# Rework of the expert loop: the scatter matmuls deferred into the next expert's turn, and the give and hid transposes reordered on PE and VectorE

A Trainium2 kernel in raw Bass, reviewed for correctness before it was run.

## The reference

~~~python
import math
import jax, jax.numpy as jnp
from jax import lax
import numpy as np
D_MODEL = 1024
BATCH = 1
SEQ = 256
DEPTH = 2
HEAD_DIM = 64
A_HEADS = D_MODEL // (4 * HEAD_DIM)
A_VDIM = 2 * HEAD_DIM
B_HEADS = D_MODEL // (2 * HEAD_DIM)
C_HEADS = D_MODEL // HEAD_DIM
Q_BLOCK = 128
N_GROUPS = 4
EXPERTS_PER_GROUP = 4
N_EXPERTS = N_GROUPS * EXPERTS_PER_GROUP
TOP_K = 2
D_EXPERT = D_MODEL
MOE_BLOCK = 128
EPS = 1e-6
N_EVEN = (DEPTH + 1) // 2
N_ODD = DEPTH // 2
kernel_name = 'hybrid_diff_stickbreak_fox_hmoe'
def rms_norm(x, g):
    xf = x.astype(jnp.float32)
    y = xf * lax.rsqrt(jnp.mean(xf * xf, axis=-1, keepdims=True) + EPS)
    return (y * g.astype(jnp.float32)).astype(x.dtype)
def to_heads(x, n, d):
    b, s, _ = x.shape
    return x.reshape(b, s, n, d).transpose(0, 2, 1, 3)
def from_heads(x):
    b, h, s, d = x.shape
    return x.transpose(0, 2, 1, 3).reshape(b, s, h * d)
def to_blocks(x):
    b, h, s = x.shape[:3]
    y = x.reshape((b, h, s // Q_BLOCK, Q_BLOCK) + x.shape[3:])
    return jnp.moveaxis(y, 2, 0)
def from_blocks(y):
    y = jnp.moveaxis(y, 0, 2)
    b, h, nb, q = y.shape[:4]
    return y.reshape((b, h, nb * q) + y.shape[4:])
def alibi_slopes(n):
    return np.array([2.0 ** (-8.0 * (i + 1) / n) for i in range(n)], dtype=np.float32)
def diff_attention(q1, q2, k1, k2, v, lam):
    s_len = q1.shape[2]
    scale = HEAD_DIM ** -0.5
    kpos = jnp.arange(s_len)
    slopes = jnp.asarray(alibi_slopes(A_HEADS))
    def block(args):
        qb1, qb2, i = args
        tpos = i * Q_BLOCK + jnp.arange(Q_BLOCK)
        dist = (tpos[:, None] - kpos[None, :]).astype(jnp.float32)
        causal = dist >= 0
        bias = -slopes[:, None, None] * dist
        def probs(qb, k):
            sc = jnp.einsum('bhqd,bhkd->bhqk', qb, k).astype(jnp.float32) * scale + bias
            return jax.nn.softmax(jnp.where(causal, sc, -jnp.inf), axis=-1)
        p = probs(qb1, k1) - lam * probs(qb2, k2)
        return jnp.einsum('bhqk,bhkd->bhqd', p.astype(v.dtype), v)
    nb = s_len // Q_BLOCK
    out = lax.map(block, (to_blocks(q1), to_blocks(q2), jnp.arange(nb)))
    return from_blocks(out)
def stick_breaking_attention(q, k, v):
    s_len = q.shape[2]
    scale = HEAD_DIM ** -0.5
    kpos = jnp.arange(s_len)
    def block(args):
        qb, i = args
        tpos = i * Q_BLOCK + jnp.arange(Q_BLOCK)
        before = tpos[:, None] > kpos[None, :]
        z = jnp.einsum('bhqd,bhkd->bhqk', qb, k).astype(jnp.float32) * scale
        log_beta = jax.nn.log_sigmoid(z)
        log_keep = jnp.where(before, jax.nn.log_sigmoid(-z), 0.0)
        acc = lax.cumsum(log_keep, axis=3, reverse=True) - log_keep
        w = jnp.where(before, jnp.exp(log_beta + acc), 0.0)
        return jnp.einsum('bhqk,bhkd->bhqd', w.astype(v.dtype), v)
    nb = s_len // Q_BLOCK
    out = lax.map(block, (to_blocks(q), jnp.arange(nb)))
    return from_blocks(out)
def forgetting_attention(q, k, v, cum_logf):
    s_len = q.shape[2]
    scale = HEAD_DIM ** -0.5
    kpos = jnp.arange(s_len)
    def block(args):
        qb, fb, i = args
        tpos = i * Q_BLOCK + jnp.arange(Q_BLOCK)
        causal = tpos[:, None] >= kpos[None, :]
        sc = jnp.einsum('bhqd,bhkd->bhqk', qb, k).astype(jnp.float32) * scale
        sc = sc + (fb[..., :, None] - cum_logf[..., None, :])
        p = jax.nn.softmax(jnp.where(causal, sc, -jnp.inf), axis=-1)
        return jnp.einsum('bhqk,bhkd->bhqd', p.astype(v.dtype), v)
    nb = s_len // Q_BLOCK
    out = lax.map(block, (to_blocks(q), to_blocks(cum_logf), jnp.arange(nb)))
    return from_blocks(out)
def even_mixer(h, w_in, q_gain, k_gain, lam_q1, lam_k1, lam_q2, lam_k2, subln_g, w_out, layer):
    b, s, _ = h.shape
    qa = A_HEADS * 2 * HEAD_DIM
    va = A_HEADS * A_VDIM
    qb = B_HEADS * HEAD_DIM
    cuts = list(np.cumsum([qa, qa, va, qb, qb]))
    proj = h @ w_in
    a_q, a_k, a_v, b_q, b_k, b_v = jnp.split(proj, cuts, axis=-1)
    a_q = rms_norm(a_q.reshape(b, s, A_HEADS, 2, HEAD_DIM), q_gain)
    a_k = rms_norm(a_k.reshape(b, s, A_HEADS, 2, HEAD_DIM), k_gain)
    q1 = a_q[..., 0, :].transpose(0, 2, 1, 3)
    q2 = a_q[..., 1, :].transpose(0, 2, 1, 3)
    k1 = a_k[..., 0, :].transpose(0, 2, 1, 3)
    k2 = a_k[..., 1, :].transpose(0, 2, 1, 3)
    lam_init = 0.8 - 0.6 * math.exp(-0.3 * layer)
    f32 = jnp.float32
    lam = (jnp.exp(jnp.sum(lam_q1.astype(f32) * lam_k1.astype(f32)))
           - jnp.exp(jnp.sum(lam_q2.astype(f32) * lam_k2.astype(f32))) + lam_init)
    o_a = diff_attention(q1, q2, k1, k2, to_heads(a_v, A_HEADS, A_VDIM), lam)
    o_a = rms_norm(o_a, subln_g) * (1.0 - lam_init)
    o_b = stick_breaking_attention(to_heads(b_q, B_HEADS, HEAD_DIM),
                                   to_heads(b_k, B_HEADS, HEAD_DIM),
                                   to_heads(b_v, B_HEADS, HEAD_DIM))
    o = jnp.concatenate([from_heads(o_a), from_heads(o_b)], axis=-1)
    return o @ w_out
def odd_mixer(h, w_in, b_f, q_gain, k_gain, w_out):
    b, s, _ = h.shape
    w = C_HEADS * HEAD_DIM
    proj = h @ w_in
    q, k, v, f = jnp.split(proj, [w, 2 * w, 3 * w], axis=-1)
    q = rms_norm(q.reshape(b, s, C_HEADS, HEAD_DIM), q_gain).transpose(0, 2, 1, 3)
    k = rms_norm(k.reshape(b, s, C_HEADS, HEAD_DIM), k_gain).transpose(0, 2, 1, 3)
    v = to_heads(v, C_HEADS, HEAD_DIM)
    log_f = jax.nn.log_sigmoid(f.astype(jnp.float32) + b_f.astype(jnp.float32))
    cum = jnp.cumsum(log_f, axis=1).transpose(0, 2, 1)
    o = forgetting_attention(q, k, v, cum)
    return from_heads(o) @ w_out
def hier_moe(h, w_group, b_group, w_router, b_router, w_gate, w_up, w_down):
    b, s, d = h.shape
    xt = h.reshape(-1, d)
    n = xt.shape[0]
    f32 = jnp.float32
    g_logits = (xt @ w_group).astype(f32) + b_group.astype(f32)
    g_probs = jax.nn.softmax(g_logits, axis=-1)
    g_idx = jnp.argmax(g_logits, axis=-1).astype(jnp.int32)
    g_w = jnp.take_along_axis(g_probs, g_idx[:, None], axis=1)
    e_logits = ((xt @ w_router).astype(f32) + b_router.astype(f32)).reshape(n, N_GROUPS, EXPERTS_PER_GROUP)
    e_in = jnp.take_along_axis(e_logits, g_idx[:, None, None], axis=1)[:, 0]
    top_v, top_i = lax.top_k(e_in, TOP_K)
    top_w = jax.nn.softmax(top_v, axis=-1) * g_w
    expert = g_idx[:, None] * EXPERTS_PER_GROUP + top_i.astype(jnp.int32)
    nk = n * TOP_K
    e_flat = expert.reshape(-1)
    w_flat = top_w.reshape(-1)
    tok_flat = jnp.arange(nk, dtype=jnp.int32) // TOP_K
    order = jnp.argsort(e_flat)
    e_sorted = e_flat[order]
    counts = jnp.bincount(e_flat, length=N_EXPERTS)
    starts = jnp.cumsum(counts) - counts
    padded = (counts + MOE_BLOCK - 1) // MOE_BLOCK * MOE_BLOCK
    pad_ends = jnp.cumsum(padded)
    pad_starts = pad_ends - padded
    dest = pad_starts[e_sorted] + jnp.arange(nk) - starts[e_sorted]
    n_blocks = -(-nk // MOE_BLOCK) + N_EXPERTS
    p = n_blocks * MOE_BLOCK
    tok_buf = jnp.zeros((p,), jnp.int32).at[dest].set(tok_flat[order])
    w_buf = jnp.zeros((p,), f32).at[dest].set(w_flat[order])
    x_buf = xt[tok_buf].reshape(n_blocks, MOE_BLOCK, d)
    blk_e = jnp.searchsorted(pad_ends, jnp.arange(n_blocks) * MOE_BLOCK, side='right')
    blk_e = jnp.minimum(blk_e, N_EXPERTS - 1)
    def expert_block(args):
        xb, e = args
        return (jax.nn.silu(xb @ w_gate[e]) * (xb @ w_up[e])) @ w_down[e]
    y_buf = lax.map(expert_block, (x_buf, blk_e)).reshape(p, d)
    y_buf = y_buf * w_buf[:, None].astype(y_buf.dtype)
    out = jax.ops.segment_sum(y_buf, tok_buf, num_segments=n)
    return out.reshape(b, s, d).astype(h.dtype)
def setup_inputs(seed: int = 0) -> dict:
    key = jax.random.key(seed)
    ks = iter(jax.random.split(key, 32))
    nrm = lambda shape, scale: jax.random.normal(next(ks), shape, jnp.float32) * scale
    gain = lambda shape: 1.0 + nrm(shape, 0.02)
    d = D_MODEL
    return {
        'x': nrm((BATCH, SEQ, d), 1.0),
        'norm_mix_g': gain((DEPTH, d)),
        'norm_ffn_g': gain((DEPTH, d)),
        'ab_w_in': nrm((N_EVEN, d, 3 * d), d ** -0.5),
        'a_q_gain': gain((N_EVEN, HEAD_DIM)),
        'a_k_gain': gain((N_EVEN, HEAD_DIM)),
        'a_lam_q1': nrm((N_EVEN, HEAD_DIM), 0.1),
        'a_lam_k1': nrm((N_EVEN, HEAD_DIM), 0.1),
        'a_lam_q2': nrm((N_EVEN, HEAD_DIM), 0.1),
        'a_lam_k2': nrm((N_EVEN, HEAD_DIM), 0.1),
        'a_subln_g': gain((N_EVEN, A_VDIM)),
        'ab_w_out': nrm((N_EVEN, d, d), d ** -0.5),
        'c_w_in': nrm((N_ODD, d, 3 * d + C_HEADS), d ** -0.5),
        'c_b_f': jax.random.uniform(next(ks), (N_ODD, C_HEADS), jnp.float32, 2.0, 5.0),
        'c_q_gain': gain((N_ODD, HEAD_DIM)),
        'c_k_gain': gain((N_ODD, HEAD_DIM)),
        'c_w_out': nrm((N_ODD, d, d), d ** -0.5),
        'moe_w_group': nrm((DEPTH, d, N_GROUPS), d ** -0.5),
        'moe_b_group': nrm((DEPTH, N_GROUPS), 0.01),
        'moe_w_router': nrm((DEPTH, d, N_EXPERTS), d ** -0.5),
        'moe_b_router': nrm((DEPTH, N_EXPERTS), 0.01),
        'moe_w_gate': nrm((DEPTH, N_EXPERTS, d, D_EXPERT), d ** -0.5),
        'moe_w_up': nrm((DEPTH, N_EXPERTS, d, D_EXPERT), d ** -0.5),
        'moe_w_down': nrm((DEPTH, N_EXPERTS, D_EXPERT, d), D_EXPERT ** -0.5),
    }
def reference(x, norm_mix_g, norm_ffn_g, ab_w_in, a_q_gain, a_k_gain, a_lam_q1, a_lam_k1,
              a_lam_q2, a_lam_k2, a_subln_g, ab_w_out, c_w_in, c_b_f, c_q_gain, c_k_gain,
              c_w_out, moe_w_group, moe_b_group, moe_w_router, moe_b_router, moe_w_gate,
              moe_w_up, moe_w_down):
    for layer in range(DEPTH):
        i = layer // 2
        h = rms_norm(x, norm_mix_g[layer])
        if layer % 2 == 0:
            mix = even_mixer(h, ab_w_in[i], a_q_gain[i], a_k_gain[i], a_lam_q1[i], a_lam_k1[i],
                             a_lam_q2[i], a_lam_k2[i], a_subln_g[i], ab_w_out[i], layer)
        else:
            mix = odd_mixer(h, c_w_in[i], c_b_f[i], c_q_gain[i], c_k_gain[i], c_w_out[i])
        x = x + mix
        h = rms_norm(x, norm_ffn_g[layer])
        x = x + hier_moe(h, moe_w_group[layer], moe_b_group[layer], moe_w_router[layer],
                         moe_b_router[layer], moe_w_gate[layer], moe_w_up[layer], moe_w_down[layer])
    return x
_drawn_inputs = setup_inputs
def setup_inputs(seed=0):
    import zlib
    import numpy as np
    out = dict(_drawn_inputs(seed))
    spreads = {}
    factors = {'a_lam_k2': 3.506,
     'c_q_gain': 8.0,
     'c_k_gain': 5.213,
     'moe_b_group': 4.358,
     'moe_b_router': 5.781}
    for name, (base, spread) in spreads.items():
        noise = np.random.default_rng([zlib.crc32(name.encode()), seed]).standard_normal(out[name].shape)
        drawn = base * np.exp(spread * noise) if base else spread * noise
        out[name] = __import__('jax').numpy.asarray(drawn.astype(out[name].dtype))
    for name, factor in factors.items():
        out[name] = (out[name] * factor).astype(out[name].dtype)
    return out
~~~

## The kernel before

This version passed the check below.

Parts that the change does not touch are left out, as marked.

~~~python
import math
from contextlib import ExitStack
import concourse.bass as bass
from concourse import mybir
F32 = mybir.dt.float32
F32R = mybir.dt.float32r
BF16 = mybir.dt.bfloat16
I32 = mybir.dt.int32
ALU = mybir.AluOpType
ACT = mybir.ActivationFunctionType
AX_X = mybir.AxisListType.X
P = 128
D = 1024
T = 256
NT = T // P
NC = D // P
HALF = D // 2
SUB = NC // 2
COLS = 512
UNITS = 6
UNIT = SUB * D
HD = 64
A_HEADS, B_HEADS, C_HEADS = 4, 8, 16
JOBS = 8
N_GROUPS, PER_GROUP = 4, 4
N_EXPERTS = N_GROUPS * PER_GROUP
NR = N_GROUPS + N_EXPERTS
RING = 8
QUAD = 4
LAPS = QUAD * UNITS // RING
SLOTS = 64
ROUNDS = T // SLOTS
EPS = 1e-6
NEG = -1e30
SW = 3 * P
LAYERS = 2
LAM_INIT = 0.8 - 0.6 * math.exp(-0.3 * 0)
STEPS = 2 * UNITS
SCALE = HD ** -0.5
EVEN_UNITS = [("norm", 0), ("norm", 4), ("v", 0), ("scaled", 8), ("plain", 12), ("v", HALF)]
ODD_UNITS = [("norm", 0), ("norm", 4), ("norm", 8), ("norm", 12), ("v", 0), ("v", HALF)]
PLAN = [EVEN_UNITS, ODD_UNITS]
class LayerSignals:
    def __init__(self, nc, ctx, layer):
        def sem(name):
            return ctx.enter_context(nc.semaphore(f"{name}_{layer}"))
# ... lines 47 to 75 left out
        self.gathered = sem("gathered")
        self.xt_ready = sem("xt_ready")
        self.gate_exp = sem("gate_exp")
        self.gate_plus = sem("gate_plus")
        self.gate_inv = sem("gate_inv")
        self.gate_act = sem("gate_act")
        self.hid_ready = sem("hid_ready")
        self.give_ready = sem("give_ready")
        self.giveT_psum = sem("giveT_psum")
        self.giveT_ready = sem("giveT_ready")
        self.hidT_psum = sem("hidT_psum")
        self.hidT_ready = sem("hidT_ready")
        self.y_ready = sem("y_ready")
        self.scattered = sem("scattered")
        self.moe_out = sem("moe_out")
        self.unit_loaded = [sem(f"unit_loaded{u}") for u in range(RING)]
# ... lines 92 to 104 left out
def trunk(nc, x, norm_mix_g, norm_ffn_g, ab_w_in, a_q_gain, a_k_gain, a_lam_q1, a_lam_k1, a_lam_q2,
          a_lam_k2, a_subln_g, ab_w_out, c_w_in, c_b_f, c_q_gain, c_k_gain, c_w_out, moe_w_group,
          moe_b_group, moe_w_router, moe_b_router, moe_w_gate, moe_w_up, moe_w_down, out):
    with ExitStack() as ctx:
        def sb(name, shape, dt=F32):
            return ctx.enter_context(nc.sbuf_tensor(name, shape, dt))
        def sem(name):
            return ctx.enter_context(nc.semaphore(name))
# ... lines 113 to 136 left out
        probs_flat = probs[:, :, :].rearrange("p a b -> p (a b)")
        ident = sb("ident", [P, P])
        ident_bf = sb("ident_bf", [P, P], BF16)
        ones_bf = sb("ones_bf", [P, P], BF16)
# ... lines 141 to 150 left out
        sel_head = sb("sel_head", [96, C_HEADS], BF16)
        slot_id = sb("slot_id", [P, 2, SLOTS])
        desc4 = sb("desc4", [P, 4])
        gain_mix = sb("gain_mix", [P, LAYERS, NC])
# ... lines 155 to 190 left out
        give = qk_flat[:, 768:1024].rearrange("p (t s) -> p t s", t=NT)
        giveT = qk_flat[:, 1024:1280]
        gate_e = qk_flat[:, 1536:2048]
        sig = qk_flat[:, 2048:2560]
        hid = qk_flat[:, 2560:3072]
        hidT = qk_flat[:, 3072:3584].rearrange("p (s t) -> p s t", s=SUB)
        y_sb = qk_flat[:, 3584:4096]
        bank = [ctx.enter_context(nc.psum_tensor(f"bank{i}", [P, COLS], F32)) for i in range(8)]
        ACC, GATE, UP, Y, MISC = bank[0:4], bank[4], bank[5], bank[6], bank[7]
        O_BANK, SUM_BANK = bank[6], bank[7]
# ... lines 201 to 225 left out
        CONSTS = 16
        GAINS, PARAMS = 16 * 8, 16 * 13
        ROUTER, FORGET, WIN = 16 * 12, 16 * 9, 16 * 2
# ... lines 229 to 231 left out
        SUBLN = 4
# ... lines 233 to 238 left out
        def wout_view(h):
            return ring[UNITS + h][:, :].rearrange("p (c n) -> p c n", n=D)
        def expert_rhs(u, s, half):
            return ring[u][:, s * D + HALF * half:s * D + HALF * (half + 1)]
        def maps_before(layer, job):
            return job + max(0, job - A_HEADS) if layer == 0 else 2 * job
# ... lines 245 to 247 left out
        def place(k, u):
            return (UNITS * k + u) % RING, (UNITS * k + u) // RING
        def turns(quad, k):
            return quad * QUAD + k
        def used(s, quad, k, u):
            slot, lap = place(k, u)
            return s.unit_used[slot], quad * LAPS + (lap + 1)
        def spread(column, shape):
            return column.to_broadcast(shape)
# ... lines 257 to 261 left out
        def map_cols(i):
            return slice(0, P) if i == 0 else slice(P, SW)
        block = ctx.enter_context(nc.Block())
        @block.sync
        def _(sp):
# ... lines 267 to 313 left out
            for layer in range(LAYERS):
# ... lines 315 to 323 left out
                last_quad = sp.value_load(last_quads[0:1, layer:layer + 1],
                                          min_val=N_EXPERTS // QUAD - 1,
                                          max_val=ROUNDS * N_EXPERTS // QUAD - 1)
                with sp.Fori(0, last_quad) as quad:
                    first = (quad & (N_EXPERTS // QUAD - 1)) * QUAD
                    for i in range(LAPS * RING):
                        k, u = (RING + i) // UNITS, (RING + i) % UNITS
                        sp.wait_ge(s.unit_used[i % RING], quad * LAPS + (i // RING + 1))
                        sp.nop(nofuse=True)
                        if k < QUAD:
                            load_unit(layer, i % RING, u, first + k)
                        else:
                            load_unit(layer, i % RING, u,
                                      ((quad + 1) & (N_EXPERTS // QUAD - 1)) * QUAD + (k - QUAD))
                for i in range((LAPS - 1) * RING):
                    k, u = (RING + i) // UNITS, (RING + i) % UNITS
                    sp.wait_ge(s.unit_used[i % RING], last_quad * LAPS + (i // RING + 1))
                    load_unit(layer, i % RING, u, N_EXPERTS - QUAD + k)
                if layer + 1 < LAYERS:
                    for u in range(UNITS):
# ... lines 344 to 352 left out
        def _(pool):
# ... lines 354 to 363 left out
            def select(out_ap, in_ap, pattern, cmp, base, mult, fill):
                return pool.affine_select(out=out_ap, in_=in_ap, pattern=pattern, compare_op=cmp,
                                          fill=fill, base=base, channel_multiplier=mult)
            own(pool.memset(ident[:, :], 0.0))
            made(select(ident[:, :], ident[:, :], [[-1, P]], ALU.not_equal, 0, 1, 1.0
                   ))
            own(pool.memset(ident_bf[:, :], 0.0))
# ... lines 371 to 377 left out
            made(pool.iota(dist[:, 0:P], [[-1, P]], base=0, channel_multiplier=1,
                      allow_small_or_imprecise_dtypes=True))
            made(pool.iota(dist[:, P:SW], [[-1, T]], base=P, channel_multiplier=1,
                      allow_small_or_imprecise_dtypes=True))
            own(pool.memset(mask_causal[:, :], 0.0))
            made(select(mask_causal[:, 0:P], mask_causal[:, 0:P], [[-1, P]], ALU.is_ge, 0, 1, NEG
# ... lines 384 to 397 left out
            made(select(strict[:, :], ones_bf[:, :], [[1, P]], ALU.is_gt, 0, -1, 0.0
                   ))
            made(pool.iota(slot_id[:, :, :], [[0, 2], [1, SLOTS]], base=0, channel_multiplier=0,
                      allow_small_or_imprecise_dtypes=True))
            own(pool.memset(sel_head[:, :], 0.0))
            for g in range(3):
                part = sel_head[32 * g:32 * (g + 1), :]
                last = select(part, part, [[-1, C_HEADS]], ALU.not_equal, 0, 1, 1.0)
                own(last)
            made(pool.iota(desc4[:, :], [[-1, 4]], base=4, channel_multiplier=0,
                      allow_small_or_imprecise_dtypes=True))
        @block.scalar
        def _(act):
# ... lines 411 to 419 left out
            def weights_high(s, u):
# ... lines 421 to 423 left out
                for h in range(2):
                    part = slice(SUB * h, SUB * (h + 1))
                    act.activation(w_high[u % 2][:, part, :], win_view(u)[:, part, :],
                                   ACT.Copy).then_inc(s.w_high, 1)
            def root_guess(s, n, r, c):
# ... lines 429 to 485 left out
            for layer in range(LAYERS):
# ... lines 487 to 497 left out
                for h in range(2):
                    part = slice(SUB * h, SUB * (h + 1))
                    act.activation(h_high[:, part, :], hT[:, part, :], ACT.Copy
                                   ).then_inc(s.h_high, 1)
                done = 0
# ... lines 503 to 543 left out
                last_quad = act.value_load(last_quads[0:1, layer:layer + 1],
                                          min_val=N_EXPERTS // QUAD - 1,
                                          max_val=ROUNDS * N_EXPERTS // QUAD - 1)
                with act.Fori(0, last_quad + 1) as quad:
                    for k in range(QUAD):
                        act.wait_ge(*used(s, quad, k, 1))
                        act.activation(gate_e, GATE[:, :], ACT.Exp, scale=-1.0).then_inc(s.gate_exp, 1)
                        act.wait_ge(s.giveT_psum, turns(quad, k + 1))
                        act.activation(giveT, GATE[:, 0:T], ACT.Copy).then_inc(s.giveT_ready, 1)
                        act.wait_ge(*used(s, quad, k, 5))
                        act.activation(y_sb, Y[:, :], ACT.Copy).then_inc(s.y_ready, 1)
        @block.vector
        def _(dve):
# ... lines 557 to 561 left out
            ts, tt, stt = nc.vector.tensor_scalar, nc.vector.tensor_tensor, nc.vector.scalar_tensor_tensor
            def root(s, n, src, r, c, count):
                xs, ys, tmp = root_x[0:r, 0:c], root_y[0:r, 0:c], root_t[0:r, 0:c]
                ts(xs, src, 1.0 / count, EPS, ALU.mult, ALU.add).then_inc(s.rsq_in, 1)
                dve.wait_ge(s.rsq_guess, n)
                own(stt(tmp, xs, -0.5, ys, ALU.mult, ALU.mult))
# ... lines 568 to 601 left out
            def first(layer, j):
# ... lines 603 to 605 left out
                for m in range(2):
                    slot = 2 * (j % 2) + m
                    dve.wait_ge(s.scores_psum, 2 * j + m + 1)
                    for i in range(NT):
                        k = 2 * m + i
                        last = nc.vector.tensor_reduce(nmax[:, j % 2, k:k + 1],
                                                       bank[2 + slot][:, map_cols(i)], AX_X, ALU.max,
                                                       negate=True)
                    last.then_inc(s.max_ready, 1)
            def second(layer, j):
# ... lines 616 to 654 left out
            def weights_low(s, u):
                for h in range(2):
                    part = slice(SUB * h, SUB * (h + 1))
                    dve.wait_ge(s.w_high, 2 * u + h + 1)
                    tt(w_low[u][:, part, :], win_view(u)[:, part, :],
                       w_high[u % 2][:, part, :].bitcast(F32), ALU.subtract).then_inc(s.w_low, 1)
            def forget_gate(s):
                z, az, _, ln1, lf = forget
# ... lines 663 to 675 left out
                for g in range(3):
                    r = slice(32 * g, 32 * (g + 1))
                    nc.vector.tensor_copy(cum_pos[r, :], cum[g][r, :])
                    last = ts(cum_neg[r, :], cum[g][r, :], -1.0, None, ALU.mult)
# ... lines 680 to 686 left out
            def route(layer):
                s = layers[layer]
                reduce = nc.vector.tensor_reduce
                dve.wait_ge(logits_psum, layer + 1)
                own(tt(lg[:, :, :], MISC[:, 0:NT * NR].rearrange("p (t n) -> p t n", t=NT),
                       b_rt[:, layer:layer + 1, :].to_broadcast([P, NT, NR]), ALU.add))
                groups = lg[:, :, 0:N_GROUPS]
# ... lines 694 to 738 left out
                for r in range(ROUNDS):
                    last = ts(slot_of[:, :, N_EXPERTS * r:N_EXPERTS * (r + 1)],
                              picked[:, :, :, :].rearrange("p t g e -> p t (g e)"),
                              -1.0 - SLOTS * r, None, ALU.add)
                own(last)
                own(reduce(most[:, 0:1], Y[:, NT * N_EXPERTS:(NT + 1) * N_EXPERTS], AX_X, ALU.max))
                own(ts(most[:, 1:2], most[:, 0:1], float(SLOTS), float((ROUNDS - 1) * N_EXPERTS // QUAD),
                       ALU.is_gt, ALU.mult))
                ts(last_quads[:, layer:layer + 1], most[:, 1:2], float(N_EXPERTS // QUAD - 1), None, ALU.add
                   ).then_inc(s.slots_ready, 1)
            own(nc.vector.memset(wf3[:, :, :], 0.0))
            nc.vector.memset(b_f[:, :], 0.0).then_inc(forget_zeroed, 1)
            nc.vector.memset(slot_of[:, :, ROUNDS * N_EXPERTS:], -1.0).then_inc(forget_zeroed, 1)
            for layer in range(LAYERS):
# ... lines 753 to 757 left out
                for h in range(2):
                    part = slice(SUB * h, SUB * (h + 1))
                    dve.wait_ge(s.h_high, h + 1)
                    tt(h_low[:, part, :], hT[:, part, :], h_high[:, part, :].bitcast(F32),
                       ALU.subtract).then_inc(s.h_low, 1)
                if layer == 1:
# ... lines 764 to 809 left out
                        o2 = oT[:, 2 * g:2 * g + 2, :].rearrange("p a b -> p (a b)")
                        stt(o2, o2, g_sub[:, :], bank[g][:, :], ALU.mult, ALU.mult
                            ).then_inc(s.sub_applied, 1)
                for q in range(4):
                    dve.wait_ge(s.out_psum, q + 1)
                    xq = x_sb[:, q // 2, HALF * (q % 2):HALF * (q % 2 + 1)]
                    tt(xq, bank[2 + q][:, :], xq, ALU.add).then_inc(s.x_mixed, 1)
                if layer == 0:
                    dve.wait_ge(router_loaded, ROUTER)
                normalise(layer, "ffn", gain_ffn)
                route(layer)
                def make_take(n):
                    for t in range(NT):
                        last = ts(take[:, t, :], slot_id[:, :, :].rearrange("p a b -> p (a b)"),
                                  slot_of[:, t, bass.ds(n, 1)], None, ALU.is_equal)
                    last.then_inc(s.take_ready, 1)
                def make_give(n):
                    for t in range(NT):
                        last = ts(give[:, t, :], slot_id[:, :, :].rearrange("p a b -> p (a b)"),
                                  slot_of[:, t, bass.ds(n, 1)], weight_of[:, t, bass.ds(n, 1)],
                                  ALU.is_equal, ALU.mult)
                    last.then_inc(s.give_ready, 1)
                def leave_gathered():
                    for h, b in enumerate((MISC, Y)):
                        last = tt(xT[:, SUB * h:SUB * (h + 1), :],
                           b[:, :].rearrange("p (c t) -> p c t", c=SUB)[:, :, 0:SLOTS],
                           gains(gain_ffn, layer, h, SLOTS), ALU.mult)
                    last.then_inc(s.xt_ready, 1)
                dve.wait_ge(s.slots_ready, 1)
                last_quad = dve.value_load(last_quads[0:1, layer:layer + 1],
                                          min_val=N_EXPERTS // QUAD - 1,
                                          max_val=ROUNDS * N_EXPERTS // QUAD - 1)
                make_take(0)
                make_give(0)
                dve.wait_ge(s.gathered, 1)
                leave_gathered()
                with dve.Fori(0, last_quad + 1) as quad:
                    for k in range(QUAD):
                        make_take(turns(quad, k + 1))
                        dve.wait_ge(s.gate_exp, turns(quad, k + 1))
                        ts(sig, gate_e, 1.0, None, ALU.add).then_inc(s.gate_plus, 1)
                        dve.wait_ge(s.gate_plus, turns(quad, k + 1))
                        nc.vector.reciprocal(sig, sig).then_inc(s.gate_inv, 1)
                        dve.wait_ge(s.gate_inv, turns(quad, k + 1))
                        tt(sig, GATE[:, :], sig, ALU.mult).then_inc(s.gate_act, 1)
                        dve.wait_ge(s.gate_act, turns(quad, k + 1))
                        dve.wait_ge(*used(s, quad, k, 3))
                        tt(hid, UP[:, :], sig, ALU.mult).then_inc(s.hid_ready, 1)
                        dve.wait_ge(s.gathered, turns(quad, k + 2))
                        leave_gathered()
                        dve.wait_ge(s.giveT_psum, turns(quad, k + 1))
                        make_give(turns(quad, k + 1))
                        dve.wait_ge(s.hidT_psum, turns(quad, k + 1))
                        nc.vector.tensor_copy(hidT, MISC[:, :].rearrange("p (s t) -> p s t", s=SUB)
                                              ).then_inc(s.hidT_ready, 1)
                dve.wait_ge(s.scattered, last_quad * QUAD + QUAD)
                for q in range(4):
                    nc.vector.tensor_copy(x_sb[:, q // 2, HALF * (q % 2):HALF * (q % 2 + 1)],
                                          ACC[q][:, :]).then_inc(s.moe_out, 1)
        @block.tensor
        def _(pe):
            mm = nc.tensor.matmul
            def tokens_across(s, n):
                for g in range(4):
                    t, h = g // 2, g % 2
                    pe.wait_ge(s.hn_ready, NT * n + t + 1)
                    for c in range(SUB):
                        last = nc.tensor.transpose(bank[2 + g][:, P * c:P * (c + 1)],
                                                   by_chunk(t, h, c), ident[:, :])
                    last.then_inc(s.ht_psum, 1)
            def scores(layer, j):
                s = layers[layer]
                banks = [bank[2 + 2 * (j % 2) + m] for m in range(2)]
                if layer == 0:
                    cq, ck = (j, A_HEADS + j) if j < A_HEADS else (4 + j, 8 + j)
                else:
                    cq, ck = j, JOBS + j
                if j >= 2:
                    pe.wait_ge(s.exp_done, 2 * (j - 1))
                if is_b(layer, j):
                    for m in range(2):
                        r = slice(HD * m, HD * (m + 1))
                        mm(banks[m][:, 0:T], qkT[r, ck, 0:P], qkT[r, cq, 0:T], start=True,
                           stop=False, skip_group_check=True)
                    for m in range(2):
                        r = slice(HD * m, HD * (m + 1))
                        mm(banks[m][:, T:SW], qkT[r, ck, P:T], qkT[r, cq, P:T], start=False,
                           stop=False, skip_group_check=True).then_inc(s.scores_psum, 1)
                    return
                for m in range(2):
                    if layer == 0:
                        mm(banks[m][:, 0:SW], ident_bf[:, :], bias_a[:, j, :], start=True, stop=False,
                           skip_group_check=True)
                        continue
                    mm(banks[m][:, 0:SW], ident_bf[:, :], mask_causal[:, :], start=True, stop=False,
                       skip_group_check=True)
                    head = sel_head[:, 2 * j + m:2 * j + m + 1]
                    for i in range(NT):
                        keys = P * (i + 1)
                        mm(banks[m][:, map_cols(i)], head.to_broadcast([96, P]), cum_neg[:, 0:keys],
                           start=False, stop=False, skip_group_check=True)
                        mm(banks[m][:, map_cols(i)], cum_pos[:, P * i:P * (i + 1)],
                           head.to_broadcast([96, keys]), start=False, stop=False,
                           skip_group_check=True)
                for i in range(NT):
                    for m in range(2):
                        r = slice(HD * m, HD * (m + 1))
                        last = mm(banks[m][:, map_cols(i)], qkT[r, cq, P * i:P * (i + 1)],
                                  qkT[r, ck, 0:P * (i + 1)], start=False, stop=(i == NT - 1),
                                  skip_group_check=True)
                        if i == NT - 1:
                            last.then_inc(s.scores_psum, 1)
            def across(layer, j):
                s = layers[layer]
                n = maps_before(layer, j)
                for m in range(maps_before(layer, j + 1) - n):
                    slot = 2 * (j % 2) + m
                    pe.wait_ge(s.p_ready, n + m + 1)
                    if is_b(layer, j):
                        b, soft = bank[2 + slot], pT[:, slot, :]
                        mm(b[:, 0:SW], neg_from[:, :], soft, start=False, stop=False,
                           skip_group_check=True)
                        mm(b[:, P:T], neg_ones[:, :], soft[:, T:SW], start=False, stop=False,
                           skip_group_check=True)
                        mm(b[:, 0:SW], ident_bf[:, :], mask_strict[:, :], start=False, stop=True,
                           skip_group_check=True).then_inc(s.t_psum, 1)
                        continue
                    if j >= 1:
                        pe.wait_ge(s.pt_dve if m else s.pt_act, j)
                    for k in range(3):
                        last = nc.tensor.transpose(bank[m][:, P * k:P * (k + 1)],
                                                   probs[:, slot, P * k:P * (k + 1)], ident[:, :])
                    last.then_inc(s.t_psum, 1)
            def weighted_values(layer, j):
# ... lines 944 to 954 left out
                if layer == 0 and j < A_HEADS:
                    heads = [(slice(0, P), P * j, P)]
                else:
                    at = HALF + P * (j - A_HEADS) if layer == 0 else P * j
                    heads = [(slice(HD * m, HD * (m + 1)), at + HD * m, HD) for m in range(2)]
                for k in range(NT):
                    for m, (r, col, n) in enumerate(heads):
                        w = source[:, slot + m, 0:T] if k == 0 else source[:, slot + m, T:SW]
                        last = mm(O_BANK[r, P * k:T], v_sb[:, k, col:col + n], w, start=(k == 0),
                                  stop=(k == NT - 1), skip_group_check=True)
                last.then_inc(s.o_psum, 1)
            def sub_sum(s, j):
                pe.wait_ge(s.o_squared, j + 1)
                mm(SUM_BANK[0:32, 0:T], slide_all[:, 31 - j:63 - j], o_squares[:, j, :],
                   start=(j == 0), stop=(j == SUBLN - 1)).then_inc(s.o_sumsq, 1)
            pe.wait_ge(consts_made, CONSTS)
            for layer in range(LAYERS):
# ... lines 972 to 974 left out
                if layer == 1:
                    pe.wait_ge(forget_loaded, FORGET)
                    for c in range(NC):
                        last = mm(O_BANK[0:96, 0:T], wf3[:, c, :], hT[:, c, :], start=(c == 0),
                                  stop=(c == NC - 1))
                    last.then_inc(s.forget_psum, 1)
                normed, spreads = norm_steps[layer], 0
                def spread_roots(g0, g1):
                    for g in range(g0, g1):
                        if g >= 4:
                            pe.wait_ge(s.root_applied, g - 3)
                        for c in range(2):
                            for m in range(2):
                                k = 2 * (2 * g + c) + m
                                last = mm(bank[2 + g % 4][HD * m:HD * (m + 1), T * c:T * (c + 1)],
                                          ident[0:32, k:k + 1].to_broadcast([32, HD]),
                                          root_y[0:32, :], start=True, stop=True)
                        last.then_inc(s.root_spread, 1)
                for j in range(STEPS):
# ... lines 994 to 1000 left out
                    for n, (w, x_part) in enumerate(((high, h_high), (low, h_high), (high, h_low))):
                        if n == 1:
                            pe.wait_ge(s.w_low, 2 * u + 2)
                        if n == 2:
                            pe.wait_ge(s.h_low, 2)
                        for half in range(1 if kind == "v" else 2):
                            for c in range(NC):
                                if kind == "v":
                                    t = j % 2
                                    last = mm(bank[j % 2][:, :], x_part[:, c, P * t:P * (t + 1)],
                                              w[:, c, :], start=(n == 0 and c == 0),
                                              stop=(n == 2 and c == NC - 1))
                                    continue
                                col = P * (2 * (j % 2) + half)
                                last = mm(bank[j % 2][:, T * half:T * (half + 1)],
                                          w[:, c, col:col + P], x_part[:, c, :],
                                          start=(n == 0 and half == 0 and c == 0),
                                          stop=(n == 2 and c == NC - 1), skip_group_check=True)
                    last.then_inc(s.proj_psum, 1)
                    if 1 <= j <= normed:
                        pe.wait_ge(s.squared, j)
                        for half in range(2):
                            c = 2 * (j - 1) + half
                            last = mm(SUM_BANK[0:32, 0:T], slide[:, 30 - 2 * c:62 - 2 * c],
                                      squares[(j - 1) % 2][:, T * half:T * (half + 1)],
                                      start=(c == 0), stop=(c == 2 * normed - 1))
                        last.then_inc(s.sumsq_psum, 1)
# ... lines 1028 to 1048 left out
                if layer == 0:
                    pe.wait_ge(s.root_done, 2)
                    for g in range(2):
                        for c in range(2):
                            h = 2 * g + c
                            last = mm(bank[g][:, T * c:T * (c + 1)],
                                      ident[0:32, h:h + 1].to_broadcast([32, P]), root_y[0:32, :],
                                      start=True, stop=True)
                        last.then_inc(s.sub_spread, 1)
                    pe.wait_ge(s.sub_applied, 2)
                pe.wait_ge(wout_loaded, 32 * (layer + 1))
                pe.wait_ge(s.o_ready, JOBS)
                pe.wait_ge(s.exp_done, 2 * JOBS)
                for q in range(4):
                    t, h = q // 2, q % 2
                    for c in range(NC):
                        last = mm(bank[2 + q][:, :], oT[:, c, P * t:P * (t + 1)],
                                  wout_view(c // SUB)[:, c % SUB, HALF * h:HALF * (h + 1)], start=(c == 0),
                                  stop=(c == NC - 1))
                    last.then_inc(s.out_psum, 1)
                tokens_across(s, 1)
                pe.wait_ge(s.ht_ready, 8)
                if layer == 0:
                    pe.wait_ge(router_loaded, ROUTER)
                for i in range(NT):
                    for c in range(NC):
                        last = mm(MISC[:, NR * i:NR * (i + 1)], hT[:, c, P * i:P * (i + 1)],
                                  w_rt[:, layer, c, :], start=(c == 0), stop=(c == NC - 1))
                last.then_inc(logits_psum, 1)
                for q in range(4):
                    last = mm(ACC[q][:, :], ident[:, :],
                              x_sb[:, q // 2, HALF * (q % 2):HALF * (q % 2 + 1)], start=True,
                              stop=False, skip_group_check=True)
                pe.wait_ge(chosen, layer + 1)
                ranks = [(0, [(before_bf, 0)]), (1, [(ones_bf, 0), (before_bf, 1)]),
                         (2, [(ones_bf, 0), (ones_bf, 1)])]
                for k, terms in ranks:
                    for n, (w, t) in enumerate(terms):
                        last = mm(Y[:, N_EXPERTS * k:N_EXPERTS * (k + 1)], w[:, :], chosen_bf[:, t, :],
                                  start=(n == 0), stop=(n == len(terms) - 1))
                last.then_inc(rank_psum, 1)
                def gather():
                    for c in range(NC):
                        b = MISC if c < SUB else Y
                        k = c % SUB
                        for t in range(NT):
                            last = mm(b[:, P * k:P * (k + 1)], by_chunk(t, c // SUB, k),
                                      take[:, t, :], start=(t == 0), stop=(t == NT - 1))
                    last.then_inc(s.gathered, 1)
                def two_halves(b, left, quad, turn, units):
                    for h, u in enumerate(units):
                        slot, lap = place(turn, u)
                        pe.wait_ge(s.unit_loaded[slot], quad * (LAPS * 16)
                                   + ((WIN if slot < UNITS else 0) + 16 * (lap + 1)))
                        for k in range(SUB):
                            for half in range(2):
                                last = mm(b[SLOTS * half:SLOTS * (half + 1), :], left(h, k),
                                          expert_rhs(slot, k, half), start=(h == 0 and k == 0),
                                          stop=(h == 1 and k == SUB - 1))
                        last.then_inc(s.unit_used[slot], 1)
                pe.wait_ge(s.slots_ready, 1)
                last_quad = pe.value_load(last_quads[0:1, layer:layer + 1],
                                          min_val=N_EXPERTS // QUAD - 1,
                                          max_val=ROUNDS * N_EXPERTS // QUAD - 1)
                pe.wait_ge(s.take_ready, 1)
                gather()
                with pe.Fori(0, last_quad + 1) as quad:
                    for k in range(QUAD):
                        now, after = turns(quad, k + 1), turns(quad, k + 2)
                        pe.wait_ge(s.xt_ready, now)
                        tokens = lambda h, c: xT[:, SUB * h + c, :]
                        two_halves(GATE, tokens, quad, k, (0, 1))
                        two_halves(UP, tokens, quad, k, (2, 3))
                        pe.wait_ge(s.take_ready, after)
                        gather()
                        pe.wait_ge(s.give_ready, now)
                        pe.wait_ge(s.gate_act, now)
                        for t in range(NT):
                            last = nc.tensor.transpose(GATE[:, P * t:P * (t + 1)], give[:, t, :],
                                                       ident[:, :])
                        last.then_inc(s.giveT_psum, 1)
                        pe.wait_ge(s.hid_ready, now)
                        pe.wait_ge(s.xt_ready, after)
                        for c in range(SUB):
                            part = hid.rearrange("p (q s) -> p s q", s=SUB)[:, c, :]
                            last = nc.tensor.transpose(MISC[:, P * c:P * (c + 1)], part, ident[:, :])
                        last.then_inc(s.hidT_psum, 1)
                        pe.wait_ge(s.hidT_ready, now)
                        two_halves(Y, lambda h, c: hidT[:, c, SLOTS * h:SLOTS * (h + 1)], quad, k,
                                   (4, 5))
                        pe.wait_ge(s.y_ready, now)
                        pe.wait_ge(s.giveT_ready, now)
                        for t in range(NT):
                            for half in range(2):
                                r = slice(SLOTS * half, SLOTS * (half + 1))
                                last = mm(ACC[2 * t + half][:, :], giveT[r, P * t:P * (t + 1)],
                                          y_sb[r, :], start=False, stop=False,
                                          skip_group_check=True)
                        last.then_inc(s.scattered, 1)
INPUTS = ["x", "norm_mix_g", "norm_ffn_g", "ab_w_in", "a_q_gain", "a_k_gain", "a_lam_q1", "a_lam_k1",
          "a_lam_q2", "a_lam_k2", "a_subln_g", "ab_w_out", "c_w_in", "c_b_f", "c_q_gain", "c_k_gain",
          "c_w_out", "moe_w_group", "moe_b_group", "moe_w_router", "moe_b_router", "moe_w_gate",
          "moe_w_up", "moe_w_down"]
def kernel(**inputs):
    import numpy as np
    from concourse import bacc
    from concourse.bass_utils import run_bass_kernel_spmd
    nc = bacc.Bacc("TRN2", target_bir_lowering=False, num_devices=1)
    arrays, args = {}, []
    for name in INPUTS:
        a = np.ascontiguousarray(inputs[name])
        arrays[f"in_{name}"] = a
        args.append(nc.dram_tensor(f"in_{name}", a.shape, mybir.dt.from_np(a.dtype),
                                   kind="ExternalInput").ap())
    args.append(nc.dram_tensor("out_0", (1, T, D), F32, kind="ExternalOutput").ap())
    trunk(nc, *args)
    r = run_bass_kernel_spmd(nc, [arrays], core_ids=[0])
    return r.results[0]["out_0"]
~~~

## The change

The change hides the evacuation of the expert output behind the next expert's work. PE no longer stops at the end of each turn for ScalarE to copy `Y` and `giveT`; it starts the next expert's gate and up projections and scatters the previous expert after the next gather. The hid transposes move ahead of the give transposes, so that `hidT` reaches the down projection sooner. The last scatter of each group of four runs after the inner loop, so the count of `scattered` is unchanged.

~~~diff
--- before.py
+++ after.py
@@ -856,13 +856,13 @@
                         dve.wait_ge(*used(s, quad, k, 3))
                         tt(hid, UP[:, :], sig, ALU.mult).then_inc(s.hid_ready, 1)
                         dve.wait_ge(s.gathered, turns(quad, k + 2))
                         leave_gathered()
-                        dve.wait_ge(s.giveT_psum, turns(quad, k + 1))
-                        make_give(turns(quad, k + 1))
                         dve.wait_ge(s.hidT_psum, turns(quad, k + 1))
                         nc.vector.tensor_copy(hidT, MISC[:, :].rearrange("p (s t) -> p s t", s=SUB)
                                               ).then_inc(s.hidT_ready, 1)
+                        dve.wait_ge(s.giveT_psum, turns(quad, k + 1))
+                        make_give(turns(quad, k + 1))
                 dve.wait_ge(s.scattered, last_quad * QUAD + QUAD)
                 for q in range(4):
                     nc.vector.tensor_copy(x_sb[:, q // 2, HALF * (q % 2):HALF * (q % 2 + 1)],
                                           ACC[q][:, :]).then_inc(s.moe_out, 1)
@@ -1105,8 +1105,17 @@
                                 last = mm(b[SLOTS * half:SLOTS * (half + 1), :], left(h, k),
                                           expert_rhs(slot, k, half), start=(h == 0 and k == 0),
                                           stop=(h == 1 and k == SUB - 1))
                         last.then_inc(s.unit_used[slot], 1)
+                def scatter(count):
+                    pe.wait_ge(s.y_ready, count)
+                    pe.wait_ge(s.giveT_ready, count)
+                    for t in range(NT):
+                        for half in range(2):
+                            r = slice(SLOTS * half, SLOTS * (half + 1))
+                            last = mm(ACC[2 * t + half][:, :], giveT[r, P * t:P * (t + 1)],
+                                      y_sb[r, :], start=False, stop=False, skip_group_check=True)
+                    last.then_inc(s.scattered, 1)
                 pe.wait_ge(s.slots_ready, 1)
                 last_quad = pe.value_load(last_quads[0:1, layer:layer + 1],
                                           min_val=N_EXPERTS // QUAD - 1,
                                           max_val=ROUNDS * N_EXPERTS // QUAD - 1)
@@ -1119,33 +1128,29 @@
                         tokens = lambda h, c: xT[:, SUB * h + c, :]
                         two_halves(GATE, tokens, quad, k, (0, 1))
                         two_halves(UP, tokens, quad, k, (2, 3))
                         pe.wait_ge(s.take_ready, after)
+                        if k >= 1:
+                            pe.wait_ge(s.y_ready, turns(quad, k))
                         gather()
+                        if k >= 1:
+                            scatter(turns(quad, k))
+                        pe.wait_ge(s.hid_ready, now)
+                        pe.wait_ge(s.xt_ready, after)
+                        for c in range(SUB):
+                            part = hid.rearrange("p (q s) -> p s q", s=SUB)[:, c, :]
+                            last = nc.tensor.transpose(MISC[:, P * c:P * (c + 1)], part, ident[:, :])
+                        last.then_inc(s.hidT_psum, 1)
                         pe.wait_ge(s.give_ready, now)
                         pe.wait_ge(s.gate_act, now)
                         for t in range(NT):
                             last = nc.tensor.transpose(GATE[:, P * t:P * (t + 1)], give[:, t, :],
                                                        ident[:, :])
                         last.then_inc(s.giveT_psum, 1)
-                        pe.wait_ge(s.hid_ready, now)
-                        pe.wait_ge(s.xt_ready, after)
-                        for c in range(SUB):
-                            part = hid.rearrange("p (q s) -> p s q", s=SUB)[:, c, :]
-                            last = nc.tensor.transpose(MISC[:, P * c:P * (c + 1)], part, ident[:, :])
-                        last.then_inc(s.hidT_psum, 1)
                         pe.wait_ge(s.hidT_ready, now)
                         two_halves(Y, lambda h, c: hidT[:, c, SLOTS * h:SLOTS * (h + 1)], quad, k,
                                    (4, 5))
-                        pe.wait_ge(s.y_ready, now)
-                        pe.wait_ge(s.giveT_ready, now)
-                        for t in range(NT):
-                            for half in range(2):
-                                r = slice(SLOTS * half, SLOTS * (half + 1))
-                                last = mm(ACC[2 * t + half][:, :], giveT[r, P * t:P * (t + 1)],
-                                          y_sb[r, :], start=False, stop=False,
-                                          skip_group_check=True)
-                        last.then_inc(s.scattered, 1)
+                    scatter(turns(quad, QUAD))
 INPUTS = ["x", "norm_mix_g", "norm_ffn_g", "ab_w_in", "a_q_gain", "a_k_gain", "a_lam_q1", "a_lam_k1",
           "a_lam_q2", "a_lam_k2", "a_subln_g", "ab_w_out", "c_w_in", "c_b_f", "c_q_gain", "c_k_gain",
           "c_w_out", "moe_w_group", "moe_b_group", "moe_w_router", "moe_b_router", "moe_w_gate",
           "moe_w_up", "moe_w_down"]
~~~

## The check

The check is the build for the chip, then a run in the instruction-level simulator with its race detector on. The run must end, and the outputs must be finite and agree with the reference within bounds. The ways it can end:

A. it passes
B. a data race: two accesses to the same memory (SBUF, PSUM or DRAM) that nothing orders, a PSUM bank conflict among them
C. a semaphore race: a wait that different increments can meet, or an increment or clear that is not ordered with a wait and can change what the wait sees
D. deadlock or hang: instructions wait on each other for ever, whether the build finds the cycle, the simulator stops, or the run times out
E. NaN or inf turns up in an output or on the way
F. wrong values: finite, but they differ from the reference by more than the check allows
G. a read of memory that was never written or still holds another tile's data, or an access out of bounds
H. the build refuses the kernel: no space, an operand or instruction that the hardware rules do not allow, or a check of the builder such as low-precision accumulation
I. the chip stops the program with an error

## The review, before the run

Let n = `turns(quad, k)`. In a turn PE now does GATE, UP, gather, scatter of the previous turn, hid transposes, give transposes, then the down projection. The removed end-of-turn waits on `y_ready` and `giveT_ready` also protected PSUM banks, so each bank they covered has to be closed again.

**Y bank.** ScalarE reads it in `act.activation(y_sb, Y[:, :], ACT.Copy)`. PE's next write is the following `gather()`. For k >= 1 the new `pe.wait_ge(s.y_ready, turns(quad, k))` comes before that gather. For k = 0 the trailing `scatter(turns(quad, QUAD))` of the previous quad has already waited. Safe. VectorE's read of Y in `leave_gathered` is closed by `xt_ready >= after`.

**MISC bank.** VectorE's read of the gathered half is closed by `xt_ready >= after`, ahead of the hid transposes. Its `hidT` copy is closed by `hidT_ready >= now`, ahead of the down projection and so ahead of the next gather. Safe.

**UP bank.** VectorE's read is closed by `hid_ready >= now`. Safe.

**GATE bank.** It is written twice per turn, by `two_halves(GATE, ...)` and then by the give transposes.
- The reads of the gate values (Exp on ScalarE, the multiply on VectorE) are closed by `gate_act >= now` before the transposes.
- The second read is `act.activation(giveT, GATE[:, 0:T], ACT.Copy)`, which signals `giveT_ready`. PE's next write to the bank is `two_halves(GATE, tokens, quad, k, (0, 1))` of the next turn.

Take quad 0, k = 0 going to k = 1. After the give transposes PE passes these waits before it writes GATE again:
- `hidT_ready >= 1`, from VectorE, whose copy waited only on `hidT_psum`; that increment now precedes the give transposes.
- `unit_loaded` for units 4 and 5.
- `xt_ready >= 2`, already met before the hid transposes.
- `unit_loaded` for the next unit 0. In the first quad SP's loads for these units come before its loop; the loads inside the loop wait on `unit_used`, which PE itself increments.

None of these depends on ScalarE's giveT copy. The first `giveT_ready` wait, and the `y_ready` wait that would imply it through ScalarE's order, come after both GATE and UP have been rewritten. In the old code `pe.wait_ge(s.giveT_ready, now)` at the end of the turn closed this.

So the ScalarE read of `GATE[:, 0:T]` and the PE write to the same bank are unordered at three of the four turn boundaries. Only k = 3 into the next quad is covered. The down projection's 16 matmuls probably give the copy ample time, so the numbers would likely still be right. That is timing, not an order. The Trainium skill's PSUM page says the hardware does not arbitrate between two engines on one bank and quadrant.

**SBUF buffers.**
- `giveT` is rewritten after `giveT_psum` of the next turn, which PE issues after the deferred scatter. Safe.
- `y_sb` is rewritten after `used(..., 5)` of the next turn, also after the scatter. Safe.
- `give` is rewritten after `giveT_psum`. `hidT` and `hid` are rewritten after later PE increments. `take` is rewritten after `gathered`. Safe.
- `xT` is rewritten after `gathered`, which follows GATE and UP on PE. Safe.

**Counts and deadlock.** There are three scatters inside the loop and one after it, four per quad, matching `last_quad * QUAD + QUAD`. The give transposes need `give_ready >= n+1`, made by VectorE in its previous turn after that turn's `giveT_psum`. VectorE now waits for `hidT_psum` before `giveT_psum`, in PE's new order. The y_ready wait before gather needs only work that PE has already issued. No cycle.

**Numerics and build.** The matmuls, shapes and flags are unchanged, and accumulation into ACC keeps its expert order. No new operand forms appear.

The place that deserves the least trust is the GATE bank between the giveT copy and the next gate projection.

A 0.11, B 0.83, C 0.02, D 0.02, E 0.005, F 0.01, G 0.002, H 0.002, I 0.001

Forecast: B

## The result

The version failed with a data race.

~~~text
PsumBankConflict: PSUM bank conflict (core 0): PE WRITE(bank4) and the earlier Activation READ(bank4) both use PSUM bank 4, partitions 0-31, and nothing orders them: the earlier instruction is Activation instruction #99 and engine PE is only synchronized with Activation instructions through #98. Two engines may not access one 2048-byte PSUM bank within the same 32-partition quadrant at the same time, reads included and whether or not their bytes overlap (here partitions 0-127 on Activation and 0-63 on PE): the bank is one single-ported RAM per partition and the hardware does not arbitrate. On trn2 the NEFF runs to completion and NRT reports TRAINIUM_NC_ERROR_TYPE_PSUM_COLLISION (NRT_EXEC_COMPLETED_WITH_ERR, code 1004), a colliding read can return corrupted data and a colliding Activation or DVE write is mostly dropped; measured for every pairing of a PE write, an Activation read or write and a DVE read or write in one block, clean across quadrants and across banks. Order the two with a semaphore wait, or put them on different banks. (neuron-cc's scheduler fences such pairs, in a pass concourse does not run; Tile serializes the accesses to each PSUM bank.)
Prior Instruction I-885 : ACT Activation wait:S[giveT_psum_0]>=R[Activation_tmp_882] out=[dt.float32@qkT_set+1024:[[4096, 128], [1, 256]]] in=[dt.float32@bank4_set:[[512, 128], [1, 256]], 0, 1, 0] func=ActivationFunctionType.Copy  update:S[giveT_ready_0]++1
Current Instruction I-3233 :  PE Matmult wait:S[unit_loaded6_0]>=R[PE_tmp_3230] out=[dt.float32@bank4_set:[[512, 64], [1, 512]]] in=[dt.float32@ring6_set:[[4096, 128], [1, 512]], dt.float32@qkT_set:[[4096, 128], [1, 64]]] start_tensor_calc=True stop_tensor_calc=False tile_size=(128, 64) tile_position=(0, 0) 
~~~

## The repair

A later version passed the same check. Against the failing version:

~~~diff
--- before.py
+++ after.py
@@ -1119,18 +1119,20 @@
                 last_quad = pe.value_load(last_quads[0:1, layer:layer + 1],
                                           min_val=N_EXPERTS // QUAD - 1,
                                           max_val=ROUNDS * N_EXPERTS // QUAD - 1)
                 pe.wait_ge(s.take_ready, 1)
                 gather()
                 with pe.Fori(0, last_quad + 1) as quad:
                     for k in range(QUAD):
                         now, after = turns(quad, k + 1), turns(quad, k + 2)
                         pe.wait_ge(s.xt_ready, now)
+                        if k >= 1:
+                            pe.wait_ge(s.giveT_ready, turns(quad, k))
                         tokens = lambda h, c: xT[:, SUB * h + c, :]
                         two_halves(GATE, tokens, quad, k, (0, 1))
                         two_halves(UP, tokens, quad, k, (2, 3))
                         pe.wait_ge(s.take_ready, after)
                         if k >= 1:
                             pe.wait_ge(s.y_ready, turns(quad, k))
                         gather()
                         if k >= 1:
                             scatter(turns(quad, k))
~~~

## Why

The fault is a write after a read on `GATE`, which is `bank[4]`, with no semaphore between the two engines. ScalarE reads the bank in `act.activation(giveT, GATE[:, 0:T], ACT.Copy).then_inc(s.giveT_ready, 1)`. PE next writes it in `two_halves(GATE, tokens, quad, k, (0, 1))` of the following turn.

In the earlier version every turn ended with `pe.wait_ge(s.y_ready, now)` and `pe.wait_ge(s.giveT_ready, now)`. Those waits stood before the scatter because the scatter reads `y_sb` and `giveT`. They also kept PE off bank 4 until ScalarE had finished with it. The change moved them into `scatter(count)`. For k >= 1 that call comes after GATE, UP and the gather of the next turn, so PE waits only after it has already overwritten the bank.

The message fits this at one exact place. The PE instruction writes bank 4 with `start_tensor_calc=True` and waits on `unit_loaded6_0`. `place(k, u)` gives slot (6k + u) % 8. For unit 0 the slots at k = 0, 1, 2, 3 are 0, 6, 4, 2. Slot 6 is therefore the gate projection at k = 1, and the prior instruction, waiting on `giveT_psum_0`, is a giveT copy.

After the give transposes of turn k = 0, PE passes these waits before that matmul:
- `hidT_ready`. VectorE's `hidT` copy waits on `hidT_psum`, and nothing before it in VectorE's order waits on this turn's giveT copy.
- `unit_loaded` for units 4 and 5, and then for unit 0 of the next turn. In the first quad these loads come before SP's printed loop, in lines left out; the loads inside that loop wait on `unit_used`, raised by PE.
- `xt_ready`, raised by VectorE after `gathered`.

None of them rests on the giveT copy. The latest ScalarE work PE knows of is the Exp of the same turn, through `gate_exp` and then `gate_act`. That agrees with "only synchronized with Activation instructions through #98" when the copy is #99, although the numbers themselves are not counted out here.

The repair adds two lines before the gate projection: `if k >= 1:` and `pe.wait_ge(s.giveT_ready, turns(quad, k))`. `giveT_ready` rises by one per turn, on the copy itself, so at k = 1 the wait needs 4·quad + 1. Only the copies up to the previous turn can supply that count. This makes a real order rather than hiding the report.

The condition covers k = 1, 2 and 3. At k = 0 of a later quad, `scatter(turns(quad, QUAD))` has already waited for the fourth copy. At k = 0 of the first quad no giveT copy of that layer precedes.

The new wait cannot deadlock. The copy needs `giveT_psum`, raised by PE in the previous turn, and the ScalarE work before it needs only earlier PE increments. For k >= 1, the `giveT_ready` wait inside `scatter` is now already met.

The repair consists of those two lines, so the VectorE reorder, the transpose order, the deferred scatter and the `y_ready` wait before the gather all passed unchanged.

The run shows one boundary, k = 0 to k = 1. The other two follow from the same code but were not reported. Neither the cost of the added wait nor how much overlap remains is shown.

## On a chip

It can do harm: the Trainium skill's PSUM page says the chip does not arbitrate such accesses, that the run ends with status 1004, and that a colliding read can return wrong data. By the code, a copy delayed past the matmuls would also put gate products into `giveT`, and so wrong weights into the scatter. Sixteen down-projection matmuls stand between the two, so whether they would overlap in practice is not shown by any run.

## The review in hindsight

The review was right in both place and letter. The deciding step was to treat the removed end-of-turn waits as guards of banks, "so each bank they covered has to be closed again", and not only as guards of the scatter's inputs. For `GATE` it listed every wait PE passes between the give transposes and the next gate projection, and concluded "None of these depends on ScalarE's giveT copy."

The tool message matches the boundary it worked through, k = 0 to k = 1: slot 6 in the message is unit 0 at k = 1. Its statement that "Only k = 3 into the next quad is covered" agrees with the `if k >= 1` of the repair. It also separated likely timing from order when it noted that sixteen matmuls probably give the copy time. The places it closed as safe were left unchanged by the repair, and that version passed.

## What to carry to other kernels

When a wait is moved later so that work overlaps, list every buffer and PSUM bank it protected, not only the operands of the instruction it stood beside. For each one, find the next write in the new order, and the next read too where the old wait covered a write (for a PSUM bank, the next access by another engine, reads included), and name a wait before it which rests on the last access that the old wait covered. A bank used for two purposes in one turn needs this for both reads, and distance in the instruction stream is not an order.
